# A change to a kernel

A Trainium2 kernel in Tile. Each change is traced through the code before it is run; then its result is given, and at the end why.

## The inputs

From the reference program:

~~~python
D_MODEL = 2048
BATCH = 1
SEQ = 256
DEPTH = 2
HEAD_DIM = 128
ATTN_WIDTH = D_MODEL // 2
N_Q_HEADS = ATTN_WIDTH // HEAD_DIM
N_KV_HEADS = max(1, N_Q_HEADS // 4)
GQA_GROUP = N_Q_HEADS // N_KV_HEADS
KV_WIDTH = N_KV_HEADS * HEAD_DIM
WINDOW = 128
BLOCK = 128
GMLP_WIDTH = D_MODEL - ATTN_WIDTH
GMLP_HEAD_DIM = 128
N_GMLP_HEADS = GMLP_WIDTH // GMLP_HEAD_DIM
CHUNK = 128
IN_WIDTH = ATTN_WIDTH + 2 * KV_WIDTH + 2 * GMLP_WIDTH
D_FF = 5632
CONV_WIDTH = 3
ROPE_THETA = 10000.0
EPS = 1e-6
MASK_VALUE = -1e30
kernel_name = "hybrid_window_gqa_sgu_convffn_encoder"
_drawn_inputs = setup_inputs
def setup_inputs(seed: int = 0) -> dict:
    key = jax.random.key(seed)
    ks = jax.random.split(key, 20)
    f32 = jnp.float32
    nrm = lambda k, shape, scale: jax.random.normal(k, shape, f32) * scale
    res_scale = (2.0 * DEPTH) ** -0.5
    return {
        "x": jax.random.normal(ks[0], (BATCH, SEQ, D_MODEL), f32),
        "norm1_g": 1.0 + nrm(ks[1], (DEPTH, D_MODEL), 0.02),
        "w_in": nrm(ks[2], (DEPTH, D_MODEL, IN_WIDTH), D_MODEL ** -0.5),
        "q_norm_g": 1.0 + nrm(ks[3], (DEPTH, HEAD_DIM), 0.02),
        "k_norm_g": 1.0 + nrm(ks[4], (DEPTH, HEAD_DIM), 0.02),
        "sink": nrm(ks[5], (DEPTH, N_Q_HEADS), 0.5),
        "sgu_ln_g": 1.0 + nrm(ks[6], (DEPTH, GMLP_WIDTH), 0.02),
        "sgu_ln_b": nrm(ks[7], (DEPTH, GMLP_WIDTH), 0.02),
        "w_s": nrm(ks[8], (DEPTH, N_GMLP_HEADS, CHUNK, CHUNK), 0.5 * CHUNK ** -0.5),
        "b_s": 1.0 + nrm(ks[9], (DEPTH, N_GMLP_HEADS, CHUNK), 0.02),
        "attn_out_g": 1.0 + nrm(ks[10], (DEPTH, ATTN_WIDTH), 0.02),
        "sgu_out_g": 1.0 + nrm(ks[11], (DEPTH, GMLP_WIDTH), 0.02),
        "w_o": nrm(ks[12], (DEPTH, D_MODEL, D_MODEL), D_MODEL ** -0.5 * res_scale),
        "norm2_g": 1.0 + nrm(ks[13], (DEPTH, D_MODEL), 0.02),
        "w_up": nrm(ks[14], (DEPTH, D_MODEL, 2 * D_FF), D_MODEL ** -0.5),
        "conv_w": nrm(ks[15], (DEPTH, CONV_WIDTH, 2 * D_FF), CONV_WIDTH ** -0.5),
        "conv_b": nrm(ks[16], (DEPTH, 2 * D_FF), 0.01),
        "w_down": nrm(ks[17], (DEPTH, D_FF, D_MODEL), D_FF ** -0.5 * res_scale),
    }
def setup_inputs(seed=0):
    import zlib
    import numpy as np
    out = dict(_drawn_inputs(seed))
    spreads = {}
    factors = {'norm1_g': 3.239,
     'q_norm_g': 8.0,
     'k_norm_g': 8.0,
     'sink': 8.0,
     'sgu_ln_g': 8.0,
     'sgu_ln_b': 8.0,
     'b_s': 7.399,
     'attn_out_g': 6.052,
     'sgu_out_g': 6.297,
     'norm2_g': 5.563,
     'conv_b': 8.0}
    for name, (base, spread) in spreads.items():
        noise = np.random.default_rng([zlib.crc32(name.encode()), seed]).standard_normal(out[name].shape)
        drawn = base * np.exp(spread * noise) if base else spread * noise
        out[name] = __import__('jax').numpy.asarray(drawn.astype(out[name].dtype))
    for name, factor in factors.items():
        out[name] = (out[name] * factor).astype(out[name].dtype)
    return out
~~~

## The kernel

This version passes the check below. Parts that the changes do not touch are left out, as marked.

~~~python
from contextlib import ExitStack
import concourse.bass as bass
import concourse.tile as tile
from concourse import mybir
from concourse.masks import make_identity
from concourse._compat import with_exitstack
F32 = mybir.dt.float32
F32R = mybir.dt.float32r
U16 = mybir.dt.uint16
AF = mybir.ActivationFunctionType
ALU = mybir.AluOpType
AX = mybir.AxisListType
P = 128
D = 2048
SEQ = 256
DEPTH = 2
DFF = 5632
HD = 128
NQ = 8
EPS = 1e-6
MASKED = -1e30
LOWEST = -3e38
NK = D // P
NF = DFF // P
W = 512
KB = 4
UW = 256
UB = 8
AHEAD = 100000
WARM = 10
C_N1, C_AG, C_SG, C_N2, C_CW = 0, 16, 24, 32, 48
N_COL = 48 + 4 * 2 * NF
R_QG, R_KG, R_SINK, R_LG, R_LB, R_BS = 0, 128, 256, 264, 264 + 1024, 264 + 2048
@with_exitstack
def encoder(ctx: ExitStack, tc: tile.TileContext, xT, x, w_in, w_gu, w_o, w_up, w_down, wsT, pcol, prow, rope, out):
    nc = tc.nc
    pool = lambda name, bufs, **kw: ctx.enter_context(tc.tile_pool(name=name, bufs=bufs, **kw))
    const = pool("const", 1)
    lay = pool("lay", 2)
    slots = pool("slots", 43)
    rowp = pool("rowp", 4)
    evp = pool("evp", 4)
    rawp = pool("rawp", 3)
    hip = pool("hip", 4)
    lop = pool("lop", 4)
    scr = pool("scr", 4)
    small = pool("small", 2)
    mmp = pool("mmp", 3, space=bass.MemoryType.PSUM)
    tpp = pool("tpp", 2, space=bass.MemoryType.PSUM)
    def sl(shape, dt=F32):
        return slots.tile(shape, dt, tag="sl", name="sl")
    def row(tag):
        return rowp.tile([P, W], F32, tag=tag, name=tag)
    def ev():
        return evp.tile([P, 2, SEQ], F32, tag="ev", name="ev")
    def sc(shape):
        return scr.tile(shape, F32, tag="sc", name="sc")
    def st(shape, tag):
        return small.tile(shape, F32, tag=tag, name=tag)
    def mm():
        return mmp.tile([P, 2, W], F32, tag="mm", name="mm")
    def tp(shape):
        return tpp.tile(shape, F32, tag="tp", name="tp")
    xr = const.tile([P, 2, D], F32, tag="xr", name="xr")
    def urgent():
        return tc.high_priority(offset=AHEAD)
    def load_first(dst, src):
        tc.keep_in_program_order(nc.sync.dma_start(dst, src))
    with urgent():
        pc = lay.tile([P, N_COL], F32, tag="pc", name="pc")
        nc.scalar.dma_start(pc[:, :C_CW], pcol[0, :, :C_CW])
    ones = const.tile([P, P], F32, tag="ones", name="ones")
    with urgent():
        nc.vector.memset(ones, 1.0)
        warm = tp([P, P])
        for _ in range(WARM):
            nc.tensor.matmul(warm, ones, ones, start=True, stop=True)
        xs = [sl([P, 2, SEQ]) for _ in range(2)]
        first_raws = [rawp.tile([P, 4 * W], F32, tag="raw", name="raw") for _ in range(2)]
        for k in range(KB):
            load_first(xs[k // 2][:, k % 2, :], xT[:, k, :])
            load_first(first_raws[0][:, k * W : (k + 1) * W], w_in[0, 2, :, k * W : (k + 1) * W])
        for k in range(KB):
            load_first(first_raws[1][:, k * W : (k + 1) * W], w_in[0, 0, :, k * W : (k + 1) * W])
    mhalf = const.tile([P, 8], F32, tag="mhalf", name="mhalf")
    nc.scalar.activation(mhalf, ones[:, :8], AF.Copy, scale=-0.5)
    def lo_part(lo, part, hi):
        nc.vector.tensor_tensor(out=lo, in0=part, in1=hi.bitcast(F32), op=ALU.subtract)
    def split_weights(src, loaded=None, later=None, step=2 * W):
        n = src.shape[-1]
        with urgent():
            raw = loaded
            if raw is None:
                raw = rawp.tile([P, 4 * W], F32, tag="raw", name="raw")
                nc.sync.dma_start(raw[:, :n], src)
            his, los = [], []
            for h in range(0, n, 2 * W):
                hi = hip.tile([P, 2 * W], F32R, tag="hi", name="hi")
                lo = lop.tile([P, 2 * W], F32R, tag="lo", name="lo") if later is None else None
                for a in range(0, 2 * W, step):
                    part = raw[:, h + a : h + a + step]
                    cs = slice(a, a + step)
                    nc.scalar.activation(hi[:, cs], part, AF.Copy)
                    if later is None:
                        lo_part(lo[:, cs], part, hi[:, cs])
                    else:
                        later.append((part, hi[:, cs]))
                his.append(hi)
                los.append(lo)
        return his, los
    def split_later(later):
        los = []
        with urgent():
            for part, hi in later:
                lo = lop.tile([P, 2 * W], F32R, tag="lo", name="lo")
                lo_part(lo, part, hi)
                los.append(lo)
        return los
    def latest(engine=mybir.EngineType.PE):
        return next(i for i in reversed(nc.cur_bb.bb.instructions) if i.engine == engine)
    waiting = []
    def let_in():
        for step in waiting[:]:
            waiting.remove(step)
            with tc.issue_after(latest()), urgent():
                step()
    def rows_by_cols(ps, acts, src, first, last, raw=None, apart=False):
        his, los = split_weights(src, raw, None, 2 * W if raw is None else W)
        def product(m, kk, part):
            cs = slice(kk % 2 * W, (kk % 2 + 1) * W)
            w = (his if part < 2 else los)[kk // 2][:, cs]
            nc.tensor.matmul(
                ps[m], acts[kk][:, part % 2, m * P : (m + 1) * P], w,
                start=first and kk == 0 and part == 0, stop=last and kk == KB - 1 and part == 2,
            )
        if apart:
            for m in range(2):
                for kk in range(KB):
                    for part in range(3):
                        product(m, kk, part)
            return
        for kk in range(KB):
            for m in range(2):
                product(m, kk, 0)
                product(m, kk, 1)
            for m in range(2):
                product(m, kk, 2)
            if kk == 1:
                let_in()
    def take(steps):
        for step in steps:
            with tc.issue_after(latest()):
                step()
    def unit(acts, w, steps=()):
        ps = mm()
        his, los = [], []
        for b in range(0, NK, UB):
            h, lo = split_weights(w[:, b * UW : (b + UB) * UW])
            his += h
            los += lo
        def tile_of(tiles, k, i):
            c = k % KB * UW + i * P
            return tiles[k // KB][:, c : c + P]
        for k in range(NK):
            for i in range(2):
                x1 = acts[k].rearrange("p a b -> p (a b)")
                nc.tensor.matmul(ps[:, i, :], tile_of(his, k, i), x1, start=k == 0, stop=False)
            if k == 5:
                let_in()
        for i in range(2):
            for k in range(NK):
                nc.tensor.matmul(
                    ps[:, i, :SEQ], tile_of(los, k, i), acts[k][:, 0, :], start=False, stop=k == NK - 1
                )
                if i == 0 and k == 1:
                    take(steps)
        return ps
    def pair(acts, ws):
        pss, his, los, later = [mm(), mm()], [], [], []
        for n, w in enumerate(ws):
            hs = []
            for b in range(0, len(acts), UB):
                h, lo = split_weights(w[:, b * UW : (b + UB) * UW], later=later if n else None)
                hs += h
                los += lo if n == 0 else []
            for k in range(len(acts)):
                for i in range(2):
                    c = k % KB * UW + i * P
                    x1 = acts[k].rearrange("p a b -> p (a b)")
                    nc.tensor.matmul(pss[n][:, i, :], hs[k // KB][:, c : c + P], x1, start=k == 0, stop=False)
        for n in range(2):
            los = split_later(later) if n else los
            for k in range(len(acts)):
                for i in range(2):
                    c = k % KB * UW + i * P
                    nc.tensor.matmul(
                        pss[n][:, i, :SEQ], los[k // KB][:, c : c + P], acts[k][:, 0, :], start=False, stop=k == len(acts) - 1
                    )
        return pss
    def opening(acts, ws, last_step):
        pss = [mm(), mm()]
        for b0, b1 in ((0, 2), (2, 3), (3, 4)):
            w0, w1 = b0 * KB * UW, b1 * KB * UW
            if b1 - b0 == 2:
                tiles = [split_weights(w[:, w0:w1]) for w in ws]
            else:
                with urgent():
                    raw = rawp.tile([P, 4 * W], F32, tag="raw", name="raw")
                    for n, w in enumerate(ws):
                        nc.sync.dma_start(raw[:, n * 2 * W : (n + 1) * 2 * W], w[:, w0:w1])
                his, los = split_weights(raw, raw)
                tiles = [([his[n]], [los[n]]) for n in range(2)]
            for n in range(2):
                for part in range(2):
                    if b1 == 4 and n == 0 and part:
                        last_step()
                    if part or b1 == 3:
                        let_in()
                    for k in range(b0 * KB, b1 * KB):
                        w = tiles[n][part][k // KB - b0]
                        for i in range(2):
                            wb = w[:, k % KB * UW + i * P : k % KB * UW + (i + 1) * P]
                            if part:
                                nc.tensor.matmul(
                                    pss[n][:, i, :SEQ], wb, acts[k][:, 0, :], start=False, stop=k == NK - 1
                                )
                            else:
                                x1 = acts[k].rearrange("p a b -> p (a b)")
                                nc.tensor.matmul(pss[n][:, i, :], wb, x1, start=k == 0, stop=False)
        return pss
    def joined(ps):
        with urgent():
            rest = ev()
            nc.scalar.copy(rest, ps[:, :, SEQ:])
            s = ev()
            nc.vector.tensor_tensor(out=s, in0=ps[:, :, :SEQ], in1=rest, op=ALU.add)
        return s
    def split_act(src, g):
        t = sl([P, 2, SEQ], F32R)
        nc.scalar.activation(t[:, 0, :], src, AF.Copy, scale=g)
        nc.vector.scalar_tensor_tensor(
            out=t[:, 1, :], in0=src, scalar=g, in1=t[:, 0, :].bitcast(F32), op0=ALU.mult, op1=ALU.subtract
        )
        return t
    def split_plain(src):
        t = sl([P, 2, SEQ], F32R)
        nc.scalar.activation(t[:, 0, :], src, AF.Copy)
        nc.vector.tensor_tensor(out=t[:, 1, :], in0=src, in1=t[:, 0, :].bitcast(F32), op=ALU.subtract)
        return t
    def parts(src, shape):
        hi, lo = sl(shape, F32R), sl(shape, F32R)
        nc.scalar.activation(hi, src, AF.Copy)
        nc.vector.tensor_tensor(out=lo, in0=src, in1=hi.bitcast(F32), op=ALU.subtract)
        return hi, lo
    def matmul3(out, a, b, start=True, stop=True):
        nc.tensor.matmul(out, a[0], b[0], start=start, stop=False)
        nc.tensor.matmul(out, a[0], b[1], start=False, stop=False)
        nc.tensor.matmul(out, a[1], b[0], start=False, stop=stop)
    def add_squares(acc, src, first):
        if first:
            nc.scalar.activation(acc, src, AF.Square)
        else:
            junk = sc([P, 2, SEQ])
            nc.scalar.activation(junk, src, AF.Square)
            nc.vector.tensor_tensor(out=acc, in0=acc, in1=junk, op=ALU.add)
    def inv_rms(sums, n, tag, width, r=None):
        v = st([P, width], tag + "v")
        nc.vector.tensor_scalar(v, sums, 1.0 / n, EPS, op0=ALU.mult, op1=ALU.add)
        r = st([P, width], tag + "r") if r is None else r
        nc.gpsimd.tensor_tensor(out=r, in0=v, in1=mhalf[:, :width], op=ALU.pow)
        return r
    def inv_rms_cols(acc, n, tag):
        nc.vector.tensor_tensor(out=acc[:, 0, :], in0=acc[:, 0, :], in1=acc[:, 1, :], op=ALU.add)
        got = st([P, 2], tag + "r")
        def turned():
            t = tp([P, 2, P])
            for m in range(2):
                nc.tensor.transpose(t[:, m, :], acc[:, 0, m * P : (m + 1) * P], ident)
            v = st([P, 2], tag + "s")
            nc.vector.tensor_reduce(out=v, in_=t, axis=AX.X, op=ALU.add)
            inv_rms(v, n, tag, 2, got)
        waiting.append(turned)
        return got
    def sum_squares(ssq, c, by_vector=False):
        for m in range(2):
            junk = sc([P, W])
            rows = xr[:, m, c * W : (c + 1) * W]
            if by_vector:
                nc.vector.tensor_tensor_reduce(
                    out=junk, in0=rows, in1=rows, scale=1.0, scalar=0.0,
                    op0=ALU.mult, op1=ALU.add, accum_out=ssq[:, m, c : c + 1],
                )
            else:
                nc.scalar.activation(junk, rows, AF.Square, accum_out=ssq[:, m, c : c + 1])
    def inv_rms_rows(ssq, tag):
        v = st([P, 2], tag + "s")
        nc.vector.tensor_reduce(out=v, in_=ssq, axis=AX.X, op=ALU.add)
        return inv_rms(v, D, tag, 2)
    def as_rows(r):
        rb = lay.tile([P, SEQ], F32, tag="rb", name="rb")
        def turned():
            t = tp([P, SEQ])
            for m in range(2):
                nc.tensor.transpose(t[:, m * P : (m + 1) * P], r[:, m : m + 1].to_broadcast([P, P]), ident)
            nc.scalar.copy(rb, t)
        waiting.append(turned)
        return rb
    def layer_params(l, eng):
        pc = lay.tile([P, N_COL], F32, tag="pc", name="pc")
        eng.dma_start(pc[:, :C_CW], pcol[l, :, :C_CW])
        return pc
    def layer_params_rest(l, pc, eng):
        qk = lay.tile([P, 264], F32, tag="qk", name="qk")
        eng.dma_start(qk, prow[l : l + 1, 0:264].partition_broadcast(P))
        eng.dma_start(pc[:, C_CW:], pcol[l, :, C_CW:])
        return qk
    def rope_tables(qk, ropes):
# ... lines 318 to 330 left out
        nsink = lay.tile([P, NQ], F32, tag="nsink", name="nsink")
        nc.vector.tensor_scalar_mul(nsink, qk[:, R_SINK : R_SINK + NQ], -1.0)
        return tabs, nsink
    def gating_tables(l):
        ws = [sl([P, 4, P]) for _ in range(2)]
        for i in range(2):
            nc.sync.dma_start(ws[i], wsT[l, :, 4 * i : 4 * i + 4, :])
        rows = []
        for r0 in (R_LG, R_LB, R_BS):
            for i in range(2):
                t = sl([P, W])
                nc.sync.dma_start(t, prow[l : l + 1, r0 + i * W : r0 + (i + 1) * W].partition_broadcast(P))
                rows.append(t)
        return ws, rows
    def apart(srcs):
        halves = []
        for src in srcs:
            h = sl([P, 2, 2 * P], U16)
            nc.scalar.copy(h, src.bitcast(U16).rearrange("p (n b) -> p b n", b=2))
            halves.append(h)
        return halves
    def sent(halves):
        tall = sl([P, 4, SEQ], U16)
        for m in range(2):
            nc.sync.dma_start_transpose(tall[:, :, m * P : (m + 1) * P], halves[m].rearrange("p b n -> p (b n)"))
        return tall
    def together(tall):
        t = sl([P, 2, SEQ])
        words = t.rearrange("p a b -> p (a b)").bitcast(U16).rearrange("p (n b) -> p b n", b=2)
        nc.scalar.copy(words, tall.rearrange("p (b a) n -> p b (a n)", b=2))
        return t
    def rotate(rows, m, nh, tab):
# ... lines 363 to 368 left out
        for lo, hi in ((0, 64), (64, 0)):
            nc.vector.tensor_tensor(
                out=b[:, :, lo : lo + 64],
                in0=v[:, :, hi : hi + 64],
                in1=tab[:, 1, m, lo : lo + 64].unsqueeze(1).to_broadcast([P, nh, 64]),
                op=ALU.mult,
            )
        nc.vector.tensor_tensor(out=a, in0=a, in1=b, op=ALU.add)
        return a
    def head_squares(rows, nh, ms):
        sq = sc([P, nh * HD])
        nc.scalar.activation(sq, rows, AF.Square)
        nc.vector.tensor_reduce(out=ms, in_=sq.rearrange("p (h d) -> p h d", d=HD), axis=AX.X, op=ALU.add)
    def gained(tiles, g0, pc):
        return [split_act(t[:, i, :], pc[:, g0 + 2 * j + i : g0 + 2 * j + i + 1]) for j, t in enumerate(tiles) for i in range(2)]
    def attend(g, ps, r, kT, v, tab, qk, nsink, acc, pc, outs):
        ms = st([P, 2, 4], "qms")
        rot = []
        for m in range(2):
            q = row("q")
            with urgent():
                nc.scalar.activation(q, ps[:, m, :], AF.Copy, scale=r[:, m : m + 1])
            head_squares(q, 4, ms[:, m, :])
            rot.append(rotate(q, m, 4, tab))
        qr = inv_rms(ms.rearrange("p a b -> p (a b)"), HD, "q", 8)
        qs = st([P, 8], "qs")
        nc.vector.tensor_scalar_mul(qs, qr, HD**-0.5)
        rows = [rot[m].rearrange("p h d -> p (h d)") for m in range(2)]
        halves = [apart([rows[m][:, h : h + 2 * HD] for m in range(2)]) for h in (0, 2 * HD)]
        yield
        talls = [sent(h) for h in halves]
# ... lines 400 to 467 left out
    ident = const.tile([P, P], F32, tag="ident", name="ident")
    make_identity(nc, ident)
    mask = const.tile([P, 2, SEQ], F32, tag="mask", name="mask")
# ... lines 471 to 480 left out
    hT = []
    def next_rows(c, gain, pcs, far=False):
        halves = [sl([P, 2, 2, SEQ], U16) for _ in range(2)]
        with urgent():
            for m in range(2):
                words = xr[:, m, c * W : (c + 1) * W].bitcast(U16)
                nc.scalar.copy(halves[m], words.rearrange("p (j n b) -> p j b n", j=2, b=2))
        tall = [sl([P, 4, SEQ], U16) for _ in range(2)]
        def asked():
            for j in range(2):
                for m in range(2):
                    half = halves[m][:, j, :, :].rearrange("p b n -> p (b n)")
                    nc.sync.dma_start_transpose(tall[j][:, :, m * P : (m + 1) * P], half)
            waiting.append(joined_halves if far else lambda: waiting.append(joined_halves))
        def joined_halves():
            for j in range(2):
                t = sl([P, 2, SEQ])
                words = t.rearrange("p a b -> p (a b)").bitcast(U16).rearrange("p (n b) -> p b n", b=2)
                nc.scalar.copy(words, tall[j].rearrange("p (b a) n -> p b (a n)", b=2))
                for i in range(2):
                    g = gain + 2 * (2 * c + j) + i
                    hT.append(split_act(t[:, i, :], pcs[:, g : g + 1]))
        waiting.append(asked)
    def first_rows(b):
        with urgent():
            for j in (2 * b, 2 * b + 1):
                if b:
                    t = sl([P, 2, SEQ])
                    nc.sync.dma_start(t, xT[:, 2 * j : 2 * j + 2, :])
                else:
                    t = xs[j]
                for i in range(2):
                    c = C_N1 + 2 * j + i
                    hT.append(split_act(t[:, i, :], pc[:, c : c + 1]))
    def residual(ps, c, r=None):
        with urgent():
            for m in range(2):
                to = xr[:, m, c * W : (c + 1) * W]
                if r is None:
                    nc.vector.tensor_tensor(out=to, in0=ps[m], in1=to, op=ALU.add)
                else:
                    nc.vector.scalar_tensor_tensor(
                        out=to, in0=ps[m], scalar=r[:, m : m + 1], in1=to, op0=ALU.mult, op1=ALU.add
                    )
    ssq = st([P, 2, 4], "ssq")
    NB = NK // KB
    for l in range(DEPTH):
        pc, qk = params
        acts = hT
        def in_rows(ps, c, b):
            src = w_in[l, c, :, b * KB * W : (b + 1) * KB * W]
            raw = first_raws.pop(0) if l == 0 and first_raws else None
            rows_by_cols(ps, acts[b * KB : b * KB + KB], src, b == 0, b == NB - 1, raw)
        psk, psq = mm(), mm()
        for b in range(NB):
            if l == 0:
                first_rows(b)
                with tc.issue_after(latest(mybir.EngineType.Activation)):
                    if b == 1:
                        ropes = const.tile([P, 2, 2, HD], F32, tag="ropes", name="ropes")
# ... lines 541 to 581 left out
        def sent_keys():
            ktall.append(sent(khalves))
        def turned_keys():
            kT.extend(parts(together(ktall[0]), [P, 2, SEQ]))
        def chunk(c, steps):
            t = mm()
            ps = [t[:, m, :] for m in range(2)]
            for b in range(NB):
                in_rows(ps, c, b)
                take(steps[b])
            return t
        def group_steps(g, ps):
            it = attend(g, ps, r1, kT, vs, tabs[0], qk, nsink, acca, pc, atts)
            return lambda: next(it)
        first = group_steps(0, psq)
        first()
        ps = chunk(1, [[sent_keys], [turned_keys, first], [], [first]] if l else [[], [], [sent_keys, first], [turned_keys]])
        r1b = as_rows(r1)
        second = group_steps(1, ps)
        second()
        ws, lrows = gating_tables(l)
        vn = []
        stats = st([P, 2, 2, 6], "bns")
        for i in range(2):
            if l:
                between = [[[first], [first], [], [first]], [[first, second], [first], [second, first], [second]]]
            else:
                between = [[[first], [first], [first], [second]], [[second], [], [first], [first]]]
            ps = chunk(3 + i, between[i])
            for m in range(2):
                t = row("vn")
                with urgent():
                    nc.scalar.activation(t, ps[:, m, :], AF.Copy, scale=r1[:, m : m + 1])
                nc.scalar.activation(t, t, AF.Gelu_apprx_tanh)
                nc.vector.bn_stats(out=stats[:, m, i, :], in_=t)
                vn.append(t)
        mv = st([P, 2, 2], "mv")
        for m in range(2):
# ... lines 620 to 623 left out
        nc.gpsimd.tensor_tensor(out=rstd, in0=var, in1=mhalf[:, :2], op=ALU.pow)
        r1b2 = r1b.unsqueeze(1).to_broadcast([P, 2, SEQ])
        sg, fs = [], []
        def gated(u, mid, end):
            s = joined(unit(acts, w_gu[l, u], mid))
            take(end)
            with urgent():
                nc.vector.tensor_tensor(out=s, in0=s, in1=r1b2, op=ALU.mult)
                t = sl([P, 2, SEQ])
                nc.scalar.activation(t, s, AF.Gelu_apprx_tanh)
            sg.append(t)
# ... lines 635 to 652 left out
        def normal(i):
            for m in range(2):
                t = vn[2 * i + m]
                nc.vector.tensor_scalar(t, t, mv[:, m, 0:1], rstd[:, m : m + 1], op0=ALU.subtract, op1=ALU.mult)
                nc.vector.tensor_tensor(out=t, in0=t, in1=lrows[i], op=ALU.mult)
                nc.vector.tensor_tensor(out=t, in0=t, in1=lrows[2 + i], op=ALU.add)
        accs = sl([P, 2, SEQ])
        def gate(u):
            with urgent():
                nc.vector.tensor_tensor(out=sg[u], in0=sg[u], in1=fs[u], op=ALU.mult)
                add_squares(accs, sg[u], u == 0)
# ... lines 664 to 670 left out
        else:
# ... lines 672 to 676 left out
            gated(3, [second, lambda: spatial(1)], [second, lambda: spatial(2)])
        waiting.append(lambda: spatial(3))
        gates = []
        hT = []
        ssq = st([P, 2, 4], "ssq")
        def out_rows(half, c, r):
            t = mm()
            ps = [t[:, m, :] for m in range(2)]
            for b in range(2):
                src = w_o[l, c, :, (half * 2 + b) * KB * W : (half * 2 + b + 1) * KB * W]
                rows_by_cols(ps, (atts, gates)[half][b * KB : b * KB + KB], src, b == 0, b == 1)
            residual(ps, c, r)
# ... lines 689 to 704 left out
        more = l + 1 < DEPTH
# ... lines 706 to 708 left out
        def convolved(ps, ch):
# ... lines 710 to 712 left out
            for i in range(2):
                col = lambda j: pc[:, C_CW + j * 2 * NF + ch + i : C_CW + j * 2 * NF + ch + i + 1]
                nc.scalar.activation(t[:, i, :], s[:, i, :], AF.Identity, bias=col(3), scale=col(1))
                nc.vector.scalar_tensor_tensor(
                    out=t[:, i, 1:], in0=s[:, i, : SEQ - 1], scalar=col(0), in1=t[:, i, 1:], op0=ALU.mult, op1=ALU.add
                )
                nc.vector.scalar_tensor_tensor(
                    out=t[:, i, : SEQ - 1], in0=s[:, i, 1:], scalar=col(2), in1=t[:, i, : SEQ - 1], op0=ALU.mult, op1=ALU.add
                )
            return t
        for f0, f1 in ((0, 24), (24, NF)):
            ys = []
            for f in range(f0, f1, 2):
                y = sl([P, 2, SEQ])
                if f == 0:
                    factor = lambda: r2b2.append(as_rows(inv_rms_rows(ssq, "y")).unsqueeze(1).to_broadcast([P, 2, SEQ]))
                    ps, ps2 = opening(acts2, [w_up[l, 0], w_up[l, NF // 2]], factor)
                else:
                    ps, ps2 = pair(acts2, [w_up[l, f // 2], w_up[l, (NF + f) // 2]])
                nc.scalar.activation(y, convolved(ps, f), AF.Silu)
                t = convolved(ps2, NF + f)
                nc.vector.tensor_tensor(out=y, in0=y, in1=t, op=ALU.mult)
                for i in range(2):
                    ys.append(split_plain(y[:, i, :]))
            last = f1 == NF
            if last and more:
                hT = []
                ssq = st([P, 2, 4], "ssq")
            for c in range(4):
                end = last and not more and c == 3
                ps = [tp([P, W]) for _ in range(2)] if end else (lambda t: [t[:, m, :] for m in range(2)])(mm())
                for k in range(f0, f1, KB):
                    src = w_down[l, c, :, k * W : (k + KB) * W]
                    rows_by_cols(ps, ys[k - f0 : k - f0 + KB], src, k == f0, k + KB == f1, None, end and k + KB == f1)
                if not (last and not more):
                    residual(ps, c)
                    if last:
                        next_rows(c, C_N1, params[0], c < 3)
                        sum_squares(ssq, c)
                    continue
                for m in range(2):
                    step = W // 2 if end and m else W
                    for a in range(0, W, step):
                        to = xr[:, m, c * W + a : c * W + a + step]
                        with urgent():
                            nc.vector.tensor_tensor(out=to, in0=ps[m][:, a : a + step], in1=to, op=ALU.add)
                        (nc.scalar if end and a else nc.sync).dma_start(out[:, m, c * W + a : c * W + a + step], to)
def kernel(x, norm1_g, w_in, q_norm_g, k_norm_g, sink, sgu_ln_g, sgu_ln_b, w_s, b_s,
           attn_out_g, sgu_out_g, w_o, norm2_g, w_up, conv_w, conv_b, w_down):
    import numpy as np
    import concourse.bacc as bacc
    from concourse.bass_utils import run_bass_kernel_spmd
    a = lambda v: np.asarray(v)
    L = DEPTH
    def blocks(w, n):
        w = w.reshape(L, -1, P, w.shape[2] // n, n).transpose(0, 3, 2, 1, 4)
        return np.ascontiguousarray(w.reshape(L, w.shape[1], P, -1))
    def cols(v):
        return a(v).reshape(L, -1, P).transpose(0, 2, 1)
    wi = a(w_in)
    NG = 3 * W
    xf = a(x).reshape(SEQ, D)
    arrays = {
        "xT": np.ascontiguousarray(xf.T.reshape(NK, P, SEQ).transpose(1, 0, 2)),
        "x": np.ascontiguousarray(xf.reshape(2, P, D).transpose(1, 0, 2)),
        "w_in": blocks(np.concatenate([wi[:, :, :NG], wi[:, :, NG + D // 2 :]], axis=2), W),
        "w_gu": blocks(wi[:, :, NG : NG + D // 2], UW),
        "w_o": blocks(a(w_o), W),
        "w_up": blocks(a(w_up), UW),
        "w_down": blocks(a(w_down), W),
        "wsT": np.ascontiguousarray(a(w_s).transpose(0, 3, 1, 2)),
        "pcol": np.ascontiguousarray(
            np.concatenate(
                [cols(norm1_g), cols(attn_out_g), cols(sgu_out_g), cols(norm2_g), cols(conv_w), cols(conv_b)], axis=2
            )
        ),
        "prow": np.ascontiguousarray(
            np.concatenate(
                [a(q_norm_g), a(k_norm_g), a(sink), a(sgu_ln_g), a(sgu_ln_b), a(b_s).reshape(L, -1)], axis=1
            )
        ),
    }
    freq = (10000.0 ** (-np.arange(0, HD, 2, dtype=np.float64) / HD)).astype(np.float32)
    ang = (np.arange(SEQ, dtype=np.float32)[:, None] * freq[None, :]).astype(np.float64)
    cos, sin = np.cos(ang).astype(np.float32), np.sin(ang).astype(np.float32)
    rope = np.stack([np.concatenate([cos, cos], 1), np.concatenate([-sin, sin], 1)])
    arrays["rope"] = np.ascontiguousarray(rope.reshape(2, 2, P, HD).transpose(2, 0, 1, 3))
    nc = bacc.Bacc("TRN2", target_bir_lowering=False, num_devices=1)
    args = [
        nc.dram_tensor(f"in_{n}", v.shape, mybir.dt.from_np(v.dtype), kind="ExternalInput").ap() for n, v in arrays.items()
    ]
    out = nc.dram_tensor("out_x", (P, 2, D), F32, kind="ExternalOutput").ap()
    with tile.TileContext(nc) as tc:
        encoder(tc, *args, out)
    r = run_bass_kernel_spmd(nc, [{f"in_{n}": v for n, v in arrays.items()}], core_ids=[0])
    return np.ascontiguousarray(np.asarray(r.results[0]["out_x"]).transpose(1, 0, 2)).reshape(x.shape)
~~~

## The check

Each version is built for the chip and then run in the instruction-level simulator with its race detector on. The run must end, and the outputs must be finite and agree with the reference within bounds. A version can fail by a data race, a semaphore race, a deadlock, NaN or inf, wrong values, a read of memory that it has not written, or a refusal by the build. The simulator fills memory that was never written with NaN and refuses most reads of bytes that still belong to an earlier tile. Tile gives a tile its slot at its first write; tiles of one tag take their slots in the order in which the code first writes them, while other ready work may be reordered; a deadlock over slots is found when the kernel is built. The race detector takes semaphore waits and drains, with what follows from them, as order. Queue order serves between TensorE's matmuls and transposes, except in the row-tile case below; on another engine it does not order a compute instruction's write after an earlier compute instruction's read, whatever the distance. It also counts as data races, when nothing orders them, two engines on one PSUM bank and 32-partition quadrant, reads included; two matmuls from different row tiles of one tiling mode into one bank and quadrant; and two Pool instructions in which different Q7 cores both read or both write the same 16 partitions, the cores being counted from each operand's start partition. A wait on an engine's compute instruction covers its earlier compute instructions. Most reads of SBUF or PSUM bytes last written under another tensor's name are refused, padding included.

## Change 1, to the kernel above

~~~diff
--- before.py
+++ after.py
@@ -28,6 +28,23 @@
 UB = 8
 AHEAD = 100000
 WARM = 10
+HALVES = ((0, 22), (22, NF))
+FAST = (4, 10, 16)
+def down_blocks(fast, pair, f0, f1):
+    c = (2 * pair, 2 * pair + 1)
+    if not fast:
+        return [((n,), tuple(range(k, min(k + KB, f1))), False) for n in c for k in range(f0, f1, KB)]
+    plain = [k for k in range(f0, f1) if k - f0 - (k - f0) % 2 not in FAST]
+    out = []
+    for i in range(0, len(plain), KB):
+        ks = tuple(plain[i : i + KB])
+        out.append(((c[0],), ks, False))
+        if i // KB < len(FAST):
+            out.append((c, (f0 + FAST[i // KB], f0 + FAST[i // KB] + 1), True))
+        out.append(((c[1],), ks, False))
+    return out
+def is_fast(half, pair):
+    return half == 0 or pair == 0
 C_N1, C_AG, C_SG, C_N2, C_CW = 0, 16, 24, 32, 48
 N_COL = 48 + 4 * 2 * NF
 R_QG, R_KG, R_SINK, R_LG, R_LB, R_BS = 0, 128, 256, 264, 264 + 1024, 264 + 2048
@@ -37,20 +54,20 @@
     pool = lambda name, bufs, **kw: ctx.enter_context(tc.tile_pool(name=name, bufs=bufs, **kw))
     const = pool("const", 1)
     lay = pool("lay", 2)
-    slots = pool("slots", 43)
-    rowp = pool("rowp", 4)
+    slots = pool("slots", 48)
     evp = pool("evp", 4)
     rawp = pool("rawp", 3)
-    hip = pool("hip", 4)
-    lop = pool("lop", 4)
+    hip = pool("hip", 3)
+    lop = pool("lop", 3)
+    sump = pool("sump", 1)
     scr = pool("scr", 4)
     small = pool("small", 2)
     mmp = pool("mmp", 3, space=bass.MemoryType.PSUM)
     tpp = pool("tpp", 2, space=bass.MemoryType.PSUM)
     def sl(shape, dt=F32):
         return slots.tile(shape, dt, tag="sl", name="sl")
-    def row(tag):
-        return rowp.tile([P, W], F32, tag=tag, name=tag)
+    def row():
+        return sl([P, W])
     def ev():
         return evp.tile([P, 2, SEQ], F32, tag="ev", name="ev")
     def sc(shape):
@@ -86,34 +103,35 @@
     nc.scalar.activation(mhalf, ones[:, :8], AF.Copy, scale=-0.5)
     def lo_part(lo, part, hi):
         nc.vector.tensor_tensor(out=lo, in0=part, in1=hi.bitcast(F32), op=ALU.subtract)
-    def split_weights(src, loaded=None, later=None, step=2 * W):
+    def hi_tile():
+        return hip.tile([P, 4 * W], F32R, tag="hi", name="hi")
+    def lo_tile():
+        return lop.tile([P, 4 * W], F32R, tag="lo", name="lo")
+    def raw_tile():
+        return rawp.tile([P, 4 * W], F32, tag="raw", name="raw")
+    def split_weights(src, loaded=None, later=None, step=4 * W):
         n = src.shape[-1]
         with urgent():
             raw = loaded
             if raw is None:
-                raw = rawp.tile([P, 4 * W], F32, tag="raw", name="raw")
+                raw = raw_tile()
                 nc.sync.dma_start(raw[:, :n], src)
-            his, los = [], []
-            for h in range(0, n, 2 * W):
-                hi = hip.tile([P, 2 * W], F32R, tag="hi", name="hi")
-                lo = lop.tile([P, 2 * W], F32R, tag="lo", name="lo") if later is None else None
-                for a in range(0, 2 * W, step):
-                    part = raw[:, h + a : h + a + step]
-                    cs = slice(a, a + step)
-                    nc.scalar.activation(hi[:, cs], part, AF.Copy)
-                    if later is None:
-                        lo_part(lo[:, cs], part, hi[:, cs])
-                    else:
-                        later.append((part, hi[:, cs]))
-                his.append(hi)
-                los.append(lo)
-        return his, los
+            hi = hi_tile()
+            lo = lo_tile() if later is None else None
+            for a in range(0, n, step):
+                cs = slice(a, min(a + step, n))
+                nc.scalar.activation(hi[:, cs], raw[:, cs], AF.Copy)
+                if later is None:
+                    lo_part(lo[:, cs], raw[:, cs], hi[:, cs])
+            if later is not None:
+                later.append((raw[:, :n], hi[:, :n]))
+        return hi, lo
     def split_later(later):
         los = []
         with urgent():
             for part, hi in later:
-                lo = lop.tile([P, 2 * W], F32R, tag="lo", name="lo")
-                lo_part(lo, part, hi)
+                lo = lo_tile()
+                lo_part(lo[:, : part.shape[-1]], part, hi)
                 los.append(lo)
         return los
     def latest(engine=mybir.EngineType.PE):
@@ -125,10 +143,9 @@
             with tc.issue_after(latest()), urgent():
                 step()
     def rows_by_cols(ps, acts, src, first, last, raw=None, apart=False):
-        his, los = split_weights(src, raw, None, 2 * W if raw is None else W)
+        hi, lo = split_weights(src, raw, None, 4 * W if raw is None else W)
         def product(m, kk, part):
-            cs = slice(kk % 2 * W, (kk % 2 + 1) * W)
-            w = (his if part < 2 else los)[kk // 2][:, cs]
+            w = (hi if part < 2 else lo)[:, kk * W : (kk + 1) * W]
             nc.tensor.matmul(
                 ps[m], acts[kk][:, part % 2, m * P : (m + 1) * P], w,
                 start=first and kk == 0 and part == 0, stop=last and kk == KB - 1 and part == 2,
@@ -147,6 +164,89 @@
                 product(m, kk, 2)
             if kk == 1:
                 let_in()
+    def direct(ps, acts, src, fresh, done, apart=False):
+        hi, lo = split_weights(src)
+        def product(m, kk, part):
+            w = (hi if part < 2 else lo)[:, kk * W : (kk + 1) * W]
+            first = m not in fresh
+            fresh.add(m)
+            nc.tensor.matmul(
+                ps[m], acts[kk][:, part % 2, m * P : (m + 1) * P], w,
+                start=first, stop=done and kk == len(acts) - 1 and part == 2,
+            )
+        if apart:
+            for m in range(2):
+                for kk in range(len(acts)):
+                    for part in range(3):
+                        product(m, kk, part)
+            return
+        for kk in range(len(acts)):
+            for m in range(2):
+                product(m, kk, 0)
+                product(m, kk, 1)
+            for m in range(2):
+                product(m, kk, 2)
+            if kk == 1:
+                let_in()
+    def mixed(y):
+        t = y.rearrange("p a (m t) -> p (a m) t", t=P)
+        e = sl([P, 4, P])
+        a21 = t[:, 1:2, :].to_broadcast([P, 2, P])
+        nc.vector.tensor_tensor(out=e[:, 0:2, :], in0=a21, in1=t[:, 0:4:3, :], op=ALU.subtract)
+        nc.vector.tensor_tensor(out=e[:, 2, :], in0=t[:, 0, :], in1=e[:, 1, :], op=ALU.subtract)
+        nc.vector.tensor_tensor(out=e[:, 3, :], in0=t[:, 2, :], in1=e[:, 2, :], op=ALU.subtract)
+        return parts(e.rearrange("p a t -> p (a t)"), [P, W])
+    def seven(left, right, more, acts, mix, src, used_left, used_right, first, last):
+        with urgent():
+            raw = raw_tile()
+            nc.sync.dma_start(raw, src)
+            hi, lo, his, los = hi_tile(), lo_tile(), hi_tile(), lo_tile()
+            sums = sump.tile([P, 4 * W], F32, tag="sums", name="sums")
+            nc.scalar.activation(hi[:, : 3 * W], raw[:, : 3 * W], AF.Copy)
+            b = raw.rearrange("p (g c) -> p g c", c=W)
+            s = sums.rearrange("p (g c) -> p g c", c=W)
+            b12 = b[:, 3:4, :].to_broadcast([P, 2, W])
+            nc.vector.tensor_tensor(out=s[:, 0:2, :], in0=b12, in1=b[:, 0:3:2, :], op=ALU.add)
+            nc.vector.tensor_tensor(out=s[:, 2, :], in0=s[:, 0, :], in1=b[:, 2, :], op=ALU.add)
+            nc.vector.tensor_tensor(out=s[:, 3, :], in0=s[:, 2, :], in1=b[:, 1, :], op=ALU.add)
+            nc.scalar.activation(his, sums, AF.Copy)
+            lo_part(lo[:, : 3 * W], raw[:, : 3 * W], hi[:, : 3 * W])
+            lo_part(los, sums, his)
+        def own(kk, m):
+            return [acts[kk][:, j, m * P : (m + 1) * P] for j in range(2)]
+        def mix_of(j):
+            return [t[:, j * P : (j + 1) * P] for t in mix]
+        used_more = set() if first else set(range(4))
+        for ps, used, m, a, w, g in (
+            (left, used_left, 0, own(1, 0), (hi, lo), 1),
+            (right, used_right, 0, mix_of(3), (hi, lo), 2),
+            (more, used_more, 0, own(0, 0), (hi, lo), 0),
+            (more, used_more, 1, mix_of(2), (his, los), 2),
+            (more, used_more, 2, mix_of(1), (his, los), 0),
+            (more, used_more, 3, mix_of(0), (his, los), 1),
+            (left, used_left, 1, own(1, 1), (his, los), 3),
+        ):
+            cs = slice(g * W, (g + 1) * W)
+            new = m not in used
+            used.add(m)
+            nc.tensor.matmul(ps[m], a[0], w[0][:, cs], start=new, stop=False)
+            nc.tensor.matmul(ps[m], a[1], w[0][:, cs], start=False, stop=False)
+            nc.tensor.matmul(ps[m], a[0], w[1][:, cs], start=False, stop=ps is more and last)
+    def seven_out(more, c):
+        t, v, r = ev(), ev(), ev()
+        t, v, r = [a.rearrange("p a b -> p (a b)") for a in (t, v, r)]
+        l, h = slice(c * W, (c + 1) * W), slice((c + 1) * W, (c + 2) * W)
+        with urgent():
+            nc.scalar.copy(t, more[0])
+            nc.vector.tensor_tensor(out=v, in0=t, in1=more[1], op=ALU.subtract)
+            nc.vector.tensor_tensor(out=r, in0=more[2], in1=v, op=ALU.subtract)
+            nc.vector.tensor_tensor(out=xr[:, 1, l], in0=xr[:, 1, l], in1=more[3], op=ALU.subtract)
+            nc.vector.tensor_tensor(out=xr[:, 1, h], in0=xr[:, 1, h], in1=more[3], op=ALU.add)
+        nc.vector.tensor_tensor(out=xr[:, 0, l], in0=xr[:, 0, l], in1=t, op=ALU.add)
+        nc.vector.tensor_tensor(out=xr[:, 1, l], in0=xr[:, 1, l], in1=v, op=ALU.add)
+        nc.vector.tensor_tensor(
+            out=xr[:, :, h], in0=xr[:, :, h], in1=r.unsqueeze(1).to_broadcast([P, 2, W]), op=ALU.add
+        )
     def take(steps):
         for step in steps:
             with tc.issue_after(latest()):
@@ -156,11 +256,11 @@
         his, los = [], []
         for b in range(0, NK, UB):
             h, lo = split_weights(w[:, b * UW : (b + UB) * UW])
-            his += h
-            los += lo
+            his.append(h)
+            los.append(lo)
         def tile_of(tiles, k, i):
-            c = k % KB * UW + i * P
-            return tiles[k // KB][:, c : c + P]
+            c = k % UB * UW + i * P
+            return tiles[k // UB][:, c : c + P]
         for k in range(NK):
             for i in range(2):
                 x1 = acts[k].rearrange("p a b -> p (a b)")
@@ -181,20 +281,21 @@
             hs = []
             for b in range(0, len(acts), UB):
                 h, lo = split_weights(w[:, b * UW : (b + UB) * UW], later=later if n else None)
-                hs += h
-                los += lo if n == 0 else []
+                hs.append(h)
+                if n == 0:
+                    los.append(lo)
             for k in range(len(acts)):
                 for i in range(2):
-                    c = k % KB * UW + i * P
+                    c = k % UB * UW + i * P
                     x1 = acts[k].rearrange("p a b -> p (a b)")
-                    nc.tensor.matmul(pss[n][:, i, :], hs[k // KB][:, c : c + P], x1, start=k == 0, stop=False)
+                    nc.tensor.matmul(pss[n][:, i, :], hs[k // UB][:, c : c + P], x1, start=k == 0, stop=False)
         for n in range(2):
             los = split_later(later) if n else los
             for k in range(len(acts)):
                 for i in range(2):
-                    c = k % KB * UW + i * P
+                    c = k % UB * UW + i * P
                     nc.tensor.matmul(
-                        pss[n][:, i, :SEQ], los[k // KB][:, c : c + P], acts[k][:, 0, :], start=False, stop=k == len(acts) - 1
+                        pss[n][:, i, :SEQ], los[k // UB][:, c : c + P], acts[k][:, 0, :], start=False, stop=k == len(acts) - 1
                     )
         return pss
     def opening(acts, ws, last_step):
@@ -205,11 +306,11 @@
                 tiles = [split_weights(w[:, w0:w1]) for w in ws]
             else:
                 with urgent():
-                    raw = rawp.tile([P, 4 * W], F32, tag="raw", name="raw")
+                    raw = raw_tile()
                     for n, w in enumerate(ws):
                         nc.sync.dma_start(raw[:, n * 2 * W : (n + 1) * 2 * W], w[:, w0:w1])
-                his, los = split_weights(raw, raw)
-                tiles = [([his[n]], [los[n]]) for n in range(2)]
+                both = split_weights(raw, raw)
+                tiles = [[t[:, n * 2 * W : (n + 1) * 2 * W] for t in both] for n in range(2)]
             for n in range(2):
                 for part in range(2):
                     if b1 == 4 and n == 0 and part:
@@ -217,9 +318,9 @@
                     if part or b1 == 3:
                         let_in()
                     for k in range(b0 * KB, b1 * KB):
-                        w = tiles[n][part][k // KB - b0]
+                        w = tiles[n][part]
                         for i in range(2):
-                            wb = w[:, k % KB * UW + i * P : k % KB * UW + (i + 1) * P]
+                            wb = w[:, (k - b0 * KB) * UW + i * P : (k - b0 * KB) * UW + (i + 1) * P]
                             if part:
                                 nc.tensor.matmul(
                                     pss[n][:, i, :SEQ], wb, acts[k][:, 0, :], start=False, stop=k == NK - 1
@@ -385,7 +486,7 @@
         ms = st([P, 2, 4], "qms")
         rot = []
         for m in range(2):
-            q = row("q")
+            q = row()
             with urgent():
                 nc.scalar.activation(q, ps[:, m, :], AF.Copy, scale=r[:, m : m + 1])
             head_squares(q, 4, ms[:, m, :])
@@ -609,7 +710,7 @@
                 between = [[[first], [first], [first], [second]], [[second], [], [first], [first]]]
             ps = chunk(3 + i, between[i])
             for m in range(2):
-                t = row("vn")
+                t = row()
                 with urgent():
                     nc.scalar.activation(t, ps[:, m, :], AF.Copy, scale=r1[:, m : m + 1])
                 nc.scalar.activation(t, t, AF.Gelu_apprx_tanh)
@@ -720,8 +821,9 @@
                     out=t[:, i, : SEQ - 1], in0=s[:, i, 1:], scalar=col(2), in1=t[:, i, : SEQ - 1], op0=ALU.mult, op1=ALU.add
                 )
             return t
-        for f0, f1 in ((0, 24), (24, NF)):
-            ys = []
+        w_at = 0
+        for half, (f0, f1) in enumerate(HALVES):
+            ys, mixes = [], {}
             for f in range(f0, f1, 2):
                 y = sl([P, 2, SEQ])
                 if f == 0:
@@ -734,22 +836,19 @@
                 nc.vector.tensor_tensor(out=y, in0=y, in1=t, op=ALU.mult)
                 for i in range(2):
                     ys.append(split_plain(y[:, i, :]))
+                if f - f0 in FAST:
+                    mixes[f - f0] = mixed(y)
             last = f1 == NF
             if last and more:
                 hT = []
                 ssq = st([P, 2, 4], "ssq")
-            for c in range(4):
-                end = last and not more and c == 3
-                ps = [tp([P, W]) for _ in range(2)] if end else (lambda t: [t[:, m, :] for m in range(2)])(mm())
-                for k in range(f0, f1, KB):
-                    src = w_down[l, c, :, k * W : (k + KB) * W]
-                    rows_by_cols(ps, ys[k - f0 : k - f0 + KB], src, k == f0, k + KB == f1, None, end and k + KB == f1)
+            def done(c, ps, end):
                 if not (last and not more):
                     residual(ps, c)
                     if last:
                         next_rows(c, C_N1, params[0], c < 3)
                         sum_squares(ssq, c)
-                    continue
+                    return
                 for m in range(2):
                     step = W // 2 if end and m else W
                     for a in range(0, W, step):
@@ -757,6 +856,38 @@
                         with urgent():
                             nc.vector.tensor_tensor(out=to, in0=ps[m][:, a : a + step], in1=to, op=ALU.add)
                         (nc.scalar if end and a else nc.sync).dma_start(out[:, m, c * W + a : c * W + a + step], to)
+            for group in range(2):
+                fast = is_fast(half, group)
+                blocks = down_blocks(fast, group, f0, f1)
+                sums, fresh = {}, {}
+                n_fast = 0
+                for n, (cs, ks, sevenfold) in enumerate(blocks):
+                    end = last and not more and cs[0] == 3
+                    for c in cs:
+                        if c not in sums:
+                            t = None if end else mm()
+                            sums[c] = [tp([P, W]) for _ in range(2)] if end else [t[:, m, :] for m in range(2)]
+                            fresh[c] = set()
+                    src = w_down[l, :, w_at : w_at + len(cs) * len(ks) * W]
+                    w_at += len(cs) * len(ks) * W
+                    acts = [ys[k - f0] for k in ks]
+                    if sevenfold:
+                        if n_fast == 0:
+                            t = mm()
+                            extra = [t[:, 0, :], t[:, 1, :], tp([P, W]), tp([P, W])]
+                        seven(
+                            sums[cs[0]], sums[cs[1]], extra, acts, mixes[ks[0] - f0], src,
+                            fresh[cs[0]], fresh[cs[1]], n_fast == 0, n_fast == len(FAST) - 1,
+                        )
+                        n_fast += 1
+                        if n_fast == len(FAST):
+                            seven_out(extra, cs[0])
+                        continue
+                    c = cs[0]
+                    finished = not any(c in b[0] for b in blocks[n + 1 :])
+                    direct(sums[c], acts, src, fresh[c], finished, end and finished)
+                    if finished:
+                        done(c, sums[c], end)
 def kernel(x, norm1_g, w_in, q_norm_g, k_norm_g, sink, sgu_ln_g, sgu_ln_b, w_s, b_s,
            attn_out_g, sgu_out_g, w_o, norm2_g, w_up, conv_w, conv_b, w_down):
     import numpy as np
@@ -767,6 +898,19 @@
     def blocks(w, n):
         w = w.reshape(L, -1, P, w.shape[2] // n, n).transpose(0, 3, 2, 1, 4)
         return np.ascontiguousarray(w.reshape(L, w.shape[1], P, -1))
+    def down(w):
+        w = w.reshape(L, NF, P, 4, W)
+        places = []
+        for half, (f0, f1) in enumerate(HALVES):
+            for pair in range(2):
+                for cs, ks, fast in down_blocks(is_fast(half, pair), pair, f0, f1):
+                    if fast:
+                        places += [(ks[0], cs[0]), (ks[1], cs[0]), (ks[1], cs[1]), (ks[0], cs[1])]
+                    else:
+                        places += [(k, cs[0]) for k in ks]
+        ks, cs = (np.array(v) for v in zip(*places))
+        w = w[:, ks, :, cs, :].transpose(1, 2, 0, 3)
+        return np.ascontiguousarray(w.reshape(L, P, -1))
     def cols(v):
         return a(v).reshape(L, -1, P).transpose(0, 2, 1)
     wi = a(w_in)
@@ -779,7 +923,7 @@
         "w_gu": blocks(wi[:, :, NG : NG + D // 2], UW),
         "w_o": blocks(a(w_o), W),
         "w_up": blocks(a(w_up), UW),
-        "w_down": blocks(a(w_down), W),
+        "w_down": down(a(w_down)),
         "wsT": np.ascontiguousarray(a(w_s).transpose(0, 3, 1, 2)),
         "pcol": np.ascontiguousarray(
             np.concatenate(
@@ -797,7 +941,7 @@
     cos, sin = np.cos(ang).astype(np.float32), np.sin(ang).astype(np.float32)
     rope = np.stack([np.concatenate([cos, cos], 1), np.concatenate([-sin, sin], 1)])
     arrays["rope"] = np.ascontiguousarray(rope.reshape(2, 2, P, HD).transpose(2, 0, 1, 3))
-    nc = bacc.Bacc("TRN2", target_bir_lowering=False, num_devices=1)
+    nc = bacc.Bacc("TRN2", target_bir_lowering=False, num_devices=1, dynamic_dma_scratch_size=1024)
     args = [
         nc.dram_tensor(f"in_{n}", v.shape, mybir.dt.from_np(v.dtype), kind="ExternalInput").ap() for n, v in arrays.items()
     ]
~~~

### Trace

1. Hunks in order.
- `HALVES`, `FAST`, `down_blocks`, `is_fast`: block lists for the down projection.
- Pools: `slots` 43→48, `rowp` removed, `hip` and `lop` 3 bufs of `[P, 4*W]`, new `sump` 1; `row` uses tag `sl`.
- `split_weights`, `split_later`, `rows_by_cols`: one hi and one lo tile per block.
- New `direct`, `mixed`, `seven`, `seven_out`: tags raw, hi, lo, sl, mm, tp, ev, sums, xr.
- `unit`, `pair`: index by UB; `opening`: by `k - b0 * KB`.
- Down loop rewritten with `w_at`; host `down`; `dynamic_dma_scratch_size=1024`.

2. SBUF, KiB per partition. Before: slots 86, rowp 2 tags×4×2 = 16, hip 16, lop 16, total 134. After: slots 96, hip 24, lop 24, sump 8, total 152. Growth is 18. The scratch drops from 16 to 1 KiB, giving back 15, so the net growth is 3.
In bytes, after: slots 98304, evp 8192, rawp 24576, hip 24576, lop 24576, sump 8192, scr 8192, sum 196608. const: xr 16384, ones 512, ident 512, mask 2048, ropes 2048, mhalf 32, sum 21536. lay, twice (pc 1600, qk 1056, rb 1024, nsink 32), 7424. Printed total about 225568 against 229376−1024 = 228352. About 2700 bytes remain for `small`, some of whose allocation lines are left out. The total cannot be closed from the printed lines; this stays open.

3. Indexing. `split_weights` with n = 2048: a single step covers `hi[:, 0:2048]`; with `step=W`, four steps. `unit`: k = 15, i = 1 gives tile 1, c = 7·256+128 = 1920, ending at 2048. `opening` (0,2): w0:w1 = 0:2048, k = 7 ends at 2048. For (2,3): `src` is raw, n = 2048, each weight half is 1024 wide, k = 11 gives (11−8)·256+128+128 = 1024. All land on written columns.

4. Slots in `pair`. n = 0 takes hi 1, 2, lo 1, 2, raw 1, 2. n = 1 takes hi 3, 4 and raw 3, 4, which are held until `split_later`. Raw 1 and 2 are freed after their lo parts. Does hi 4 block? It needs hi 1, whose readers are the n = 0 hi matmuls and the `lo_part` on VectorE, already issued before. `split_later`: lo 3 is free, lo 4 needs lo 1, read by n = 0 lo matmuls that precede the n = 1 lo matmuls. No cycle arises. In `seven`, hi, his and lo, los take two of three each, and the previous `direct` precedes on TensorE.

5. Block lists. Half 0, fast: k − k%2 in {4,10,16} removes 4,5,10,11,16,17, leaving 16 plain, four groups. Order: c0 direct, seven(4,5), c1 direct, c0, seven(10,11), c1, c0, seven(16,17), c1, c0 (finished), c1 (finished). Width per pair: 8·2048+3·2048 = 11·2048 = 22·2·512. Half 1 group 1 is plain: k = 22, 26, …, 42 with last block (42,43), n = 1024; `split_weights` writes `hi[:, 0:1024]` and `direct` reads kk ≤ 1. `down` walks the same lists; `w[:, ks, :, cs, :]` has shape (176, L, P, W), and the transpose gives (L, P, 176, W). `mixes` keys 4, 10, 16 match `ks[0] - f0`.

6. Algebra. Let A[m][k] be the activation blocks: t0 = A11, t1 = A21, t2 = A12, t3 = A22, as `y` is (k, m, token). e0 = A21−A11, e1 = A21−A22, e2 = A11−A21+A22, e3 = A12−e2. Weights: b0 = B11, b1 = B21, b2 = B22, b3 = B12. raw holds B, and the sums use add: s0 = B12+B11, s1 = B12+B22, s2 = B12+B11+B22, s3 = s2+B21.
Products: left0 += A12·B21; right0 += e3·B22; M0 = A11·B11; M1 = e2·s2; M2 = e1·s0; M3 = e0·s1; left1 += A22·s3. t = M0, v = M0−M1, r = M2−v.
C11 = A12B21 + M0, which is right.
C21 = A22·s3 − M3 + M0 − M1. Write a=A11, c=A21, d=A22. Coefficient of B21: d, right. Coefficient of B11: d + a − (a−c+d) = c, right. Coefficient of B12: d − (c−a) − (a−c+d) = 0, right. Coefficient of B22: the same, 0.
C12 = e3·B22 + M2 − M0 + M1. B22: A12 − e2 + e2 = A12. B11: (c−d) − a + (a−c+d) = 0. B12: c−d+a−c+d = a. Right.
C22 = M3 + r, r = M2 − M0 + M1. B11: 0. B12: (c−a) + a = c. B22: (c−a) + (a−c+d) = d. Right.
The identity holds, and summing M over three sevens is linear. Rounding grows by a small factor on 6 of 22 k-blocks, each product keeping three hi/lo terms.

7. Accumulation flags. The Trainium skill, PSUM — Partial Sum Buffer, says a first matmul clears the written-bits of its whole bank. Each `ps[m]` is `[P, 512]` fp32, one full bank, so groups never share. `left` was started by the first direct, so `new` is false. right[0] is first written in seven 1 with `start=True`, and `fresh` then holds 0, so the c1 direct accumulates on m = 0 and starts m = 1. `more` starts at n_fast 0 and stops at 2. Each bank gets exactly one start.

8. PSUM slots. A fast group holds mm×3 (c0, c1, extra) and tp×2: all 8 banks. Does a `let_in` step need a tp tile while both are held? `waiting` steps run only in `direct` at kk == 1. In half 0, `as_rows` was flushed within `opening`. In half 1 group 0, `next_rows` is queued only at `done`, after `seven_out`, and its steps use no tp. Group 1 fast in half 0: c2 needs an mm slot; extra was released by `seven_out`, c0 and c1 by `residual`, all earlier in code. `end` takes tp for c = 3 in a plain group; that group's cs[0] is 2 then 3. No slot cycle appears.

9. `seven_out` operands. Every VectorE instruction has at most one PSUM input: `t`−more[1], more[2]−`v`, xr∓more[3]. `t`, `v`, `r` are written before their reads, three of four `ev` slots. ScalarE reads bank more[0] while VectorE reads others; where banks of one tile meet, Tile places the waits. xr updates come before `residual`, `next_rows` and the output DMA in code order, and all touch the same tile, so they are tracked. In the last layer, c0 and c1 are stored in `done`, after `seven_out`.

10. `sl` pressure. In the down phase of half 0: acts2 16 (needed by half 1), ys 22, mixes 6, total 44, within 48; transient y, e add 2 to 3. In half 1, acts2 is released before `next_rows` adds 4 to 6 plus hT growing to 16: 28+16+6 = 50 at most, but mixes are released after group 0, giving 22+16+6 = 44. In attention, `row` tiles now add to `sl` (up to 6, against 5 more slots); the peak depends on lines of `attend` and `spatial` that are left out.

11. `mixed` and `seven` views: `t[:, 0:4:3, :]` gives indices 0, 3; `b[:, 0:3:2, :]` gives 0, 2. All four of `e` and `s` are written before `parts` and the `his` copy. `hi[:, 3W:]` is unwritten, and g on (hi, lo) is only 1, 2, 0. The printed DMAs use sync and scalar queues, so the smaller scratch touches none of them.

12. Weighing. No printed line gives a fault. The open risks are SBUF space, about 2.6 KiB spare before `small`, then an `sl` deadlock in attention. The riskiest new access is right[0] started in `seven`, closed by `used.add(m)` on the shared `fresh` set. The forecast is a pass.

Verdict before the run: it passes the check (chance of passing: 66 in 100).

### Result

The version passed the check. It also gave the right result on a Trainium2 chip.

## Why change 1 passed

A near version read memory that it had not written, or went out of bounds:

~~~text
RuntimeError: Attempt to read data for sbuf tensor raw_7908 (id: 1075) accessed memory that's potentially conflicting with
  - raw_7818 (line 111, id: 1066)
~~~

From that version to this one:

~~~diff
--- before.py
+++ after.py
@@ -120,5 +120,5 @@
             lo = lo_tile() if later is None else None
             for a in range(0, n, step):
-                cs = slice(a, a + step)
+                cs = slice(a, min(a + step, n))
                 nc.scalar.activation(hi[:, cs], raw[:, cs], AF.Copy)
                 if later is None:
~~~

The fragile place is the short weight block that the new `HALVES` split creates. Each half has 22 k-blocks, so the plain group (half 1, group 1) walks k = 22, 26, 30, 34, 38, 42 and ends with the block (42, 43). There `n` = 2·512 = 1024, and `nc.sync.dma_start(raw[:, :n], src)` fills only half of the `[P, 4 * W]` raw tile. The default `step` is 2048. The line `cs = slice(a, min(a + step, n))` limits the hi copy and `lo_part` to columns 0:1024, and `direct` reads only kk = 0, 1.

The near version has `slice(a, a + step)`, so `nc.scalar.activation(hi[:, cs], raw[:, cs], AF.Copy)` reads columns 1024:2048, which this tile never received. With `rawp` at 3 bufs, those bytes still belong to an earlier raw tile. The message shows that: a read of `raw_7908` conflicting with `raw_7818`. It does not name the instruction; the hi copy is the likely reader. The deciding rule is the check's: most reads of SBUF or PSUM bytes last written under another tensor's name are refused.

The original kernel's slice was also unclamped, but it moved in pieces of at most 2 * W = 1024 columns, which would have covered a block of 1024 exactly, and its halves of 24 and 20 gave only full blocks of 2048. On a chip the stale columns would likely feed no matmul (not run).

The trace in hindsight. The forecast was right. Step 5 decided it: it found the block (42,43) with n = 1024 and the writes limited to `hi[:, 0:1024]`, though it did not quote the `min` or name the raw read; step 12 ranked right[0] in `seven` as riskiest instead. The const sum of step 2 stands: 16384+512+512+2048+2048+32 is 21536. Steps 2 and 10 rested on left-out lines (`attend`, `spatial`). The pass settles both open doubts: the SBUF total fits, and `sl` at 48 slots does not deadlock.

To carry over. When a change makes a loop's range no longer a multiple of the block size, find the short last block and check that every read of a partly loaded pool tile is clamped to the width that the DMA wrote.
